# A change to a kernel

A Trainium2 kernel in raw Bass. Each change is traced through the code before it is run; then its result is given, and at the end why.

## The inputs

From the reference program:

~~~python
D_MODEL = 1024
BATCH = 1
SEQ = 256
DEPTH = 2
NORM_EPS = 1e-6
D_FF = 2816
FFN_RES_SCALE = 0.5
CONV_K = 4
SSD_HEADS = 16
SSD_HEAD_DIM = 64
SSD_WIDTH = SSD_HEADS * SSD_HEAD_DIM
SSD_GROUPS = 2
SSD_STATE = 128
SSD_CHUNK = 128
SSD_XBC = SSD_WIDTH + 2 * SSD_GROUPS * SSD_STATE
LRU_WIDTH = 1024
LRU_BLOCKS = 16
LRU_BLOCK_DIM = LRU_WIDTH // LRU_BLOCKS
LRU_C = 8.0
HYB_IN = SSD_WIDTH + SSD_XBC + SSD_HEADS + LRU_WIDTH + LRU_WIDTH
HYB_SPLITS = (SSD_WIDTH,
              SSD_WIDTH + SSD_XBC,
              SSD_WIDTH + SSD_XBC + SSD_HEADS,
              SSD_WIDTH + SSD_XBC + SSD_HEADS + LRU_WIDTH)
HYB_OUT = SSD_WIDTH + LRU_WIDTH
DIFF_HEADS = 8
DIFF_HEAD_DIM = 64
DIFF_WIDTH = DIFF_HEADS * 2 * DIFF_HEAD_DIM
Q_BLOCK = 128
ROPE_THETA = 500000.0
ROT_DIM = DIFF_HEAD_DIM // 4
N_EVEN = (DEPTH + 1) // 2
N_ODD = DEPTH // 2
kernel_name = "hybrid_ssd_rglru_diffattn_macaron"
~~~

The reference program's inputs, by name, type and shape:

~~~text
x: float32 [1, 256, 1024]
norm_ff1: float32 [2, 1024]
ffn1_gate: float32 [2, 1024, 2816]
ffn1_up: float32 [2, 1024, 2816]
ffn1_down: float32 [2, 2816, 1024]
norm_mix: float32 [2, 1024]
norm_ff2: float32 [2, 1024]
ffn2_gate: float32 [2, 1024, 2816]
ffn2_up: float32 [2, 1024, 2816]
ffn2_down: float32 [2, 2816, 1024]
hyb_w_in: float32 [1, 1024, 4624]
ssd_conv_w: float32 [1, 4, 1536]
ssd_conv_b: float32 [1, 1536]
ssd_dt_bias: float32 [1, 16]
ssd_a_log: float32 [1, 16]
ssd_d: float32 [1, 16]
ssd_norm: float32 [1, 1024]
lru_conv_w: float32 [1, 4, 1024]
lru_conv_b: float32 [1, 1024]
lru_w_ra: float32 [1, 16, 64, 64]
lru_b_ra: float32 [1, 1024]
lru_w_ix: float32 [1, 16, 64, 64]
lru_b_ix: float32 [1, 1024]
lru_lambda: float32 [1, 1024]
hyb_w_out: float32 [1, 2048, 1024]
dif_w_qkv: float32 [1, 1024, 3072]
dif_lq1: float32 [1, 64]
dif_lk1: float32 [1, 64]
dif_lq2: float32 [1, 64]
dif_lk2: float32 [1, 64]
dif_subln: float32 [1, 128]
dif_w_o: float32 [1, 1024, 1024]
final_norm: float32 [1024]
~~~

## The kernel

This version passes the check below. Parts that the changes do not touch are left out, as marked.

~~~python
import math
from contextlib import ExitStack
import numpy as np
import concourse.bass as bass
from concourse import mybir
P = 128
D, T, FF = 1024, 256, 2816
DT, FT = D // P, FF // P
TC = T // P
F32, F32R, BF16 = mybir.dt.float32, mybir.dt.float32r, mybir.dt.bfloat16
ALU, ACT, AX = mybir.AluOpType, mybir.ActivationFunctionType, mybir.AxisListType.X
EPS = 1e-6
# ... lines 13 to 19 left out
NX, NL = XBC // P, LW // P
# ... lines 21 to 30 left out
for _name, _n in (("norm_ff1", 16), ("norm_mix", 16), ("norm_ff2", 16), ("final_norm", 8), ("ssd_conv_w", 4 * NX),
                  ("ssd_conv_b", NX), ("lru_conv_w", 4 * NL), ("lru_conv_b", NL), ("lru_b_ra", NL), ("lru_b_ix", NL),
                  ("lru_lambda", NL), ("ssd_norm", 8), ("ssd_d", 8), ("dif_subln", 1)):
# ... lines 34 to 48 left out
def trunk(nc, a, out, phases=PHASES):
    ctx = ExitStack()
    with ctx:
# ... lines 52 to 72 left out
        psum = ctx.enter_context(nc.psum_tensor("psum", [P, 8, 512], F32))
        banks = [psum[:, i, :] for i in range(8)]
# ... lines 75 to 229 left out
        def begin_hi(act, p0, k, before, ring_full=True):
# ... lines 231 to 237 left out
        def read_out(eng, pair):
# ... lines 239 to 245 left out
            elif kind == "ffn":
                eng.wait_ge(s_gu, hidden_before(n) + j + 1)
            elif kind == "hyb":
                eng.wait_ge(s_pr, j + 1)
            elif j < AH:
# ... lines 251 to 414 left out
        def ffn_tensor(pe, n, i):
# ... lines 416 to 430 left out
            def first_pair():
                hi, lo = (part.rearrange("p s (k m) -> p s k m", k=DT) for part in (whi[:, 0:2, 0:SLOT_IN], wlo[:, 0:2, 0:SLOT_IN]))
                for i, (k0, k1) in enumerate(PARTS):
# ... lines 434 to 438 left out
                    elif i == 1:
# ... lines 440 to 473 left out
        def ffn_scalar(act, n, i, before):
# ... lines 475 to 519 left out
            for e in range(DT):
# ... lines 521 to 529 left out
                if n + 1 < len(phases) and phases[n + 1][0] == "hyb":
                    if e == 3:
                        lambda_exp_of_lru(act)
                    elif e == 4:
# ... lines 534 to 540 left out
        def ffn_vector(dve, n, i, before):
# ... lines 542 to 597 left out
            for e in range(DT):
# ... lines 599 to 607 left out
                if n + 1 < len(phases) and phases[n + 1][0] == "hyb":
                    if e == 2:
                        lambda_args(dve)
                    elif e == 4:
                        lambda_u(dve)
                    elif e == 5:
# ... lines 614 to 634 left out
        s_hw = sem("s_hw")
        s_zero = sem("s_zero")
        s_wdt = sem("s_wdt")
        s_wdh = sem("s_wdh")
        s_edge = sem("s_edge")
        s_sel = sem("s_sel")
        s_pr = sem("s_pr")
        s_cv = sem("s_cv")
        s_tap = sem("s_tap")
        s_xc = sem("s_xc")
        s_dtp = sem("s_dtp")
        s_lmx = sem("s_lmx")
        s_lme = sem("s_lme")
        s_lmu = sem("s_lmu")
        s_lml = sem("s_lml")
        s_lm = sem("s_lm")
        s_hrow = sem("s_hrow")
        s_hrp = sem("s_hrp")
        s_arow = sem("s_arow")
        s_dtx = sem("s_dtx")
        s_dtt = sem("s_dtt")
        s_spx = sem("s_spx")
        s_spe = sem("s_spe")
        s_spu = sem("s_spu")
        s_spl = sem("s_spl")
        s_sp = sem("s_sp")
        s_sums = sem("s_sums")
        s_cs = sem("s_cs")
        s_cbo = sem("s_cbo")
        s_tokp = sem("s_tokp")
        s_tok = sem("s_tok")
        s_cbp = sem("s_cbp")
        s_cb = sem("s_cb")
        s_xtp = sem("s_xtp")
        s_xt = sem("s_xt")
        s_seg = sem("s_seg")
        s_er = sem("s_er")
        s_csd = sem("s_csd")
        s_csb = [sem(f"s_csb{i}") for i in range(4)]
        s_dec = sem("s_dec")
        s_m = sem("s_m")
        s_y = sem("s_y")
        s_yr = sem("s_yr")
        s_sz = sem("s_sz")
        s_yg = sem("s_yg")
        s_ysq = sem("s_ysq")
        s_ysum = sem("s_ysum")
        s_yrms = sem("s_yrms")
        s_yrb = sem("s_yrb")
        s_yn = sem("s_yn")
        s_gp = sem("s_gp")
        s_gs = sem("s_gs")
        s_ix = sem("s_ix")
        s_at = sem("s_at")
        s_v = sem("s_v")
        s_u = sem("s_u")
        s_a2 = sem("s_a2")
        s_mu = sem("s_mu")
        s_hl = sem("s_hl")
        s_gl = sem("s_gl")
        s_yb = sem("s_yb")
        s_yhi = sem("s_yhi")
        s_ylo = sem("s_ylo")
        s_bhi = sem("s_bhi")
        s_blo = sem("s_blo")
        def grid(at, n, width=T):
            return arena[:, at:at + n * width].rearrange("p (n t) -> p n t", n=n)
        xbc = grid(0, NX)
        xtok = grid(3072, TC, LW)
        sz = grid(5120, NL)
        lrw = arena[:, 7168:9216].rearrange("p (t g m) -> p t g m", t=NL, g=2)
        lx_hi = grid(9216, 4)
        lr, li, la = (grid(10240, 4), grid(7168, 4)), (grid(11264, 4), grid(8192, 4)), (grid(12288, 4), xbc[:, 8:12, :])
        pad = arena[:, 13312:13312 + 4 * (T + 3)].rearrange("p (b m t) -> p b m t", b=2, m=2)
        cbm = grid(14348, 2, 3 * P)
# ... lines 710 to 715 stand in the diff
        dt_parts = arena[0:2 * HEADS, 3584:3584 + 2 * T].rearrange("p (g t) -> p g t", g=2)
        cs = arena[0:HEADS, 16012:16268]
        erows = hid[:, 8:12, :, :].rearrange("p a b t -> p (a b t)").bitcast(F32).rearrange("p (n t) -> p n t", n=HEADS)
        csb = hid[:, 0:8, :, :].rearrange("p a b t -> p (a b) t").bitcast(F32)
        dt_rows = arena[0:HEADS, 9216:9216 + T]
        head_diag = arena[0:HEADS, 9472:9472 + 2 * HEADS].rearrange("p (k h) -> p k h", k=2)
        a_row = arena[:, 9504:9504 + HEADS]
        X_, E_, U_, L_, D_, M_, DTA, DTN = (arena[:, 9536 + 32 * k:9568 + 32 * k] for k in range(8))
        head_rows = banks[6][:, 0:2 * HEADS]
        dt_tok = banks[5][:, 2 * HEADS:4 * HEADS]
        tok = small[:, 0:80]
        sum_tok = banks[5][:, 4 * HEADS:7 * HEADS]
        sum_rows = banks[3][0:HEADS, 0:T]
        lam8 = small[:, 80:88]
        lt = [small[:, 88 + 8 * k:96 + 8 * k] for k in range(6)]
        arms = small[:, 136:138]
# ... lines 732 to 742 stand in the diff
            return xbc[:, 8 + t, :] if t < 4 else lx_hi[:, t - 4, :]
        CONV = [8, 9, 10, 11, 0, 1, 2, 3, 4, 5, 6, 7]
        OUT_BLOCKS = [(d, q) for q in range(2) for d in range(DT)]
        def out_sum(d):
            return banks[(5, 7, 6, 4, 2, 3, 0, 1)[d]][:, 0:T]
        def column(name, c):
            return vec[:, VEC[name] + c:VEC[name] + c + 1]
        cb_ps = psum[:, 6:8, :]
        XT_BANK = (4, 2, 7, 7)
        GATE_BANK = (3, 4, 2, 5)
        def chain(eng, semaphore):
            done = [0]
            def link(ins):
                ins.then_inc(semaphore, 1)
                done[0] += 1
                eng.wait_ge(semaphore, done[0])
            return link
        def softplus_ratio(dve, link, u, d, m):
            link(dve.tensor_scalar(d, u, -1.0, None, ALU.add))
            link(dve.tensor_scalar(m, d, 0.0, None, ALU.is_equal))
            link(dve.tensor_tensor(d, d, m, ALU.add))
            link(dve.reciprocal(d, d))
        def softplus_end(dve, link, x, e, l, d, m, out_):
            link(dve.tensor_tensor(l, l, m, ALU.add))
            link(dve.tensor_tensor(e, e, d, ALU.mult))
            link(dve.tensor_tensor(l, l, e, ALU.mult))
            link(dve.scalar_tensor_tensor(out_, x, 0.0, l, ALU.max, ALU.add))
        def lambda_args(dve):
            dve.wait_ge(s_vec, 16)
            dve.tensor_scalar(lt[0], vec[:, VEC["lru_lambda"]:VEC["lru_lambda"] + NL], -1.0, None,
                              ALU.mult).then_inc(s_lmx, 1)
        def lambda_exp_of_lru(act):
            act.wait_ge(s_lmx, 1)
            act.activation(lt[1], lt[0], ACT.Abs).then_inc(s_lme, 1)
            act.wait_ge(s_lme, 1)
            act.activation(lt[1], lt[1], ACT.Exp, scale=-1.0).then_inc(s_lme, 1)
        def lambda_u(dve):
            dve.wait_ge(s_lme, 2)
            dve.tensor_scalar(lt[2], lt[1], 1.0, None, ALU.add).then_inc(s_lmu, 1)
        def lambda_ln_of_lru(act):
            act.wait_ge(s_lmu, 1)
            act.activation(lt[3], lt[2], ACT.Ln).then_inc(s_lml, 1)
        def lambda_value_of_lru(dve):
            link = chain(dve, s_lm)
            dve.wait_ge(s_lmu, 1)
            softplus_ratio(dve, link, lt[2], lt[4], lt[5])
            dve.wait_ge(s_lml, 1)
            softplus_end(dve, link, lt[0], lt[1], lt[3], lt[4], lt[5], lam8)
            link(dve.tensor_scalar(lam8, lam8, 8.0, None, ALU.mult))
            link(dve.tensor_scalar(nlam8, lam8, -1.0, None, ALU.mult))
        def conv_tile(ct):
            if ct < NX:
                return xbc[:, CONV[ct], :], "ssd_conv", NX, CONV[ct]
            return lx(ct - NX), "lru_conv", NL, ct - NX
        def hyb_weights(pool):
            pool.memset(arena[:, 7168:9216], 0.0).then_inc(s_zero, 1)
            pool.wait_ge(s_zero, 1)
            for g, name in enumerate(("lru_w_ra", "lru_w_ix")):
                w = a[name][0].rearrange("(t q) i j -> q i t j", q=2)
                for q in range(2):
                    pool.dma_start(lrw[64 * q:64 * q + 64, :, g, 64 * q:64 * q + 64], w[q]).then_inc(s_hw, 16)
            pool.dma_start(wdt, a["hyb_w_in"][0][:, COL_DT:COL_DT + HEADS].rearrange("(k p) m -> p k m", p=P)
                           ).then_inc(s_hw, 16)
        def hyb_sync(sp, n, i):
            b = 2 * first[n]
            w_in, w_out = a["hyb_w_in"][0], a["hyb_w_out"][0]
            cols = [COL_XBC + P * t for t in CONV] + [COL_XB + P * t for t in range(NL)]
            cols += [COL_Z + P * t for t in range(NL)] + [COL_GATE + P * t for t in range(NL)]
            for j, c in enumerate(cols):
                if j == 18:
                    sp.wait_ge(s_cs, 1)
                    sp.dma_start(cs_rows[:, 0:T], cs).then_inc(s_csd, 16)
                    sp.wait_ge(s_er, 1)
                    sp.dma_start(cs_rows[:, T:T + P], dt_rows[:, 0:P]).then_inc(s_csd, 16)
                    sp.wait_ge(s_csd, 32)
                if j in (18, 20, 22, 24):
                    q = (j - 18) // 2
                    rows = cs_rows[4 * q:4 * q + 4, 0:T].unsqueeze(0).to_broadcast([P, 4, T])
                    sp.dma_start(csb[:, 4 * q:4 * q + 4, :], rows).then_inc(s_csb[q], 16)
                    rows = cs_rows[4 * q:4 * q + 4, T:T + P].unsqueeze(0).to_broadcast([P, 4, P])
                    sp.dma_start(erows[:, 4 * q:4 * q + 4, :], rows).then_inc(s_csb[q], 16)
                load(sp, b, b % RING, w_in[:, c:c + P].rearrange("(k p) m -> p k m", p=P), DT)
                b += 1
            for d, q in OUT_BLOCKS:
                load(sp, b, b % RING, w_out[q * LW:(q + 1) * LW, d * P:(d + 1) * P]
                     .rearrange("(k p) m -> p k m", p=P), DT)
                b += 1
        def hyb_tensor(pe, n, i):
            p0 = first[n]
            def dt_product():
                pe.wait_ge(s_wdt, 1)
                for k in range(DT):
                    mm = pe.matmul(banks[3][0:2 * HEADS, :], wdt_parts[:, k, :], xn[:, k, :, :],
                                   start=k == 0, stop=k == DT - 1)
                mm.then_inc(s_dtp, 1)
            def rows_of_heads():
                pe.wait_ge(s_hrow, 1)
                pe.matmul(head_rows, ones[0:HEADS, :], head_diag.rearrange("p k h -> p (k h)"), start=True,
                          stop=True).then_inc(s_hrp, 1)
            def dt_to_tokens():
                pe.wait_ge(s_dtx, 1)
                pe.wait_ge(s_sel, 1)
                for c in range(TC):
                    for g in range(2):
                        mm = pe.matmul(dt_tok[:, c * HEADS:(c + 1) * HEADS], dt_parts[:, g, c * P:(c + 1) * P], part_sum,
                                       start=g == 0, stop=g == 1)
                mm.then_inc(s_dtt, 1)
            def sums_of_dt():
                pe.wait_ge(s_sp, 10)
                for c in range(TC):
                    pe.matmul(sum_rows[:, c * P:(c + 1) * P], DTA[:, c * HEADS:(c + 1) * HEADS], tri, start=True, stop=True)
                pe.matmul(sum_tok[:, 0:2 * HEADS], tri, DTA, start=True, stop=True)
                pe.matmul(sum_tok[:, 2 * HEADS:], tri, DTN[:, 0:HEADS], start=True, stop=False)
                pe.matmul(sum_tok[:, 2 * HEADS:], ones, DTA[:, 0:HEADS], start=False, stop=True).then_inc(s_sums, 1)
            def c_dot_b():
                pe.wait_ge(s_xc, 4)
                pe.wait_ge(s_rms, n + 1)
                for g in range(2):
                    bm, cm, out_ = xbc[:, 8 + g, :], xbc[:, 10 + g, :], cb_ps[:, g, :]
                    pe.matmul(out_[:, 0:T], bm[:, 0:P], cm, start=True, stop=True)
                    mm = pe.matmul(out_[:, T:T + P], bm[:, P:T], cm[:, P:T], start=True, stop=True)
                mm.then_inc(s_cbp, 1)
            def x_to_tokens(g):
                pe.wait_ge(s_xc, 6 + 2 * g)
                if g == 2:
                    pe.wait_ge(s_cb, 1)
                    pe.wait_ge(s_cbo, 1)
                elif g == 3:
                    pe.wait_ge(s_xt, 3)
                for c in range(TC):
                    for m in range(2):
                        mm = pe.transpose(banks[XT_BANK[g]][:, (2 * c + m) * P:(2 * c + m + 1) * P],
                                          xbc[:, 2 * g + m, c * P:(c + 1) * P], ident)
                mm.then_inc(s_xtp, 1)
            def head_y(hd):
# ... lines 878 to 888 stand in the diff
                          stop=True).then_inc(s_y, 1)
            def lru_gates(t):
                if t == 0:
                    pe.wait_ge(s_hw, 80)
                pe.wait_ge(s_tap, 3 * (NX + t - t % 2) + 5 + t % 2)
                if t == 0:
                    pe.wait_ge(s_cs, 1)
                    pe.wait_ge(s_xt, 1)
                elif t == 2:
                    pe.wait_ge(s_xt, 2)
                    pe.wait_ge(s_tok, 1)
                elif t >= 4:
                    pe.wait_ge(s_gs, 2 * (t - 3))
                o = banks[GATE_BANK[t % 4]]
                pe.matmul(o[:, 0:T], lrw[:, t, 0, :], lx(t), start=True, stop=True)
                pe.matmul(o[:, T:2 * T], lrw[:, t, 1, :], lx(t), start=True, stop=True).then_inc(s_gp, 1)
            def group_sums():
                pe.wait_ge(s_gs, 2 * NL)
                for t in range(NL):
                    g = t // 4
                    if t % 2 == 0:
                        pe.wait_ge(s_ysq, t // 2 + 1)
                    mm = pe.matmul(banks[3 + g][:, 0:T], ones, sz[:, t, :], start=t % 4 == 0, stop=t % 4 == 3)
                    if t % 4 == 3:
                        mm.then_inc(s_ysum, 1)
            after = {s: [] for s in range(18)}
            middle = {s: [] for s in range(18)}
            after[0] += [rows_of_heads]
            middle[1] += [dt_product]
            after[1] += [dt_to_tokens]
            middle[5] += [sums_of_dt]
# ... lines 920 to 927 stand in the diff
            for j in range(18):
                read_out(pe, p0 + j - 2)
                for m in range(2):
                    b = 2 * (p0 + j) + m
                    for part in early_tiles(n) if j + m == 0 else (None,):
                        multiply(pe, b, b % RING, DT, xn, 0, half(p0 + j, m),
                                 need=(lambda t: pe.wait_ge(s_xlo, DT * n + t + 1)) if j + m == 0 else None, part=part)
                    for task in middle[j] if m == 0 else ():
                        task()
                if j == 0:
                    token_sums(pe, n)
                for task in after[j]:
                    task()
            def ready(t):
                pe.wait_ge(s_ylo if t < 8 else s_blo, t % 8 + 1)
            def out_block(k, part=None):
                d, q = OUT_BLOCKS[k]
                if q == 0 and d in (6, 7):
                    read_out(pe, p0 + 10 + d)
                b = 2 * (p0 + 18) + k
                multiply(pe, b, b % RING, DT, hid, 8 * q, out_sum(d), start=q == 0, stop=q == 1,
                         need=ready if d == 0 else None, part=part)
            for part in (range(0, 4), range(4, 8)):
                for k in range(2):
                    out_block(k, part)
            for k in range(2, DT):
                out_block(k)
            for part in (range(0, 4), range(4, 6), range(6, 8)):
                for k in range(DT, DT + RING):
                    out_block(k, part)
            for k in range(DT + RING, 2 * DT):
                out_block(k)
        def hyb_scalar(act, n, i, before):
            p0 = first[n]
            def conv_first(j):
                act.wait_ge(s_pr, j + 1)
                for m in range(2):
                    o, name, _, c = conv_tile(2 * j + m)
                    k3 = (NX if name == "ssd_conv" else NL) * 3
                    act.activation(o, pad[:, j % 2, m, 3:3 + T], ACT.Identity, scale=column(name + "_w", k3 + c),
                                   bias=column(name + "_b", c)).then_inc(s_cv, 1)
            def conv_silu(j):
                for m in range(2):
                    act.wait_ge(s_tap, 6 * j + 5 + m)
                    o = conv_tile(2 * j + m)[0]
                    act.activation(o, o, ACT.Silu).then_inc(s_xc, 1)
            def softplus_exp():
                act.wait_ge(s_hrp, 1)
                act.activation(a_row, head_rows[:, HEADS:], ACT.Exp).then_inc(s_arow, 1)
                act.wait_ge(s_spx, 1)
                act.activation(E_, X_, ACT.Abs).then_inc(s_spe, 1)
                act.wait_ge(s_spe, 1)
                act.activation(E_, E_, ACT.Exp, scale=-1.0).then_inc(s_spe, 1)
            def softplus_ln():
                act.wait_ge(s_spu, 1)
                act.activation(L_, U_, ACT.Ln).then_inc(s_spl, 1)
            def take_sums():
                act.wait_ge(s_sums, 1)
                act.activation(cs, sum_rows, ACT.Copy).then_inc(s_cs, 1)
                act.activation(tok[:, 2 * HEADS:], sum_tok, ACT.Copy).then_inc(s_tok, 1)
            def factors():
                act.activation(dt_rows[:, 0:P], sum_rows[:, P:T], ACT.Exp).then_inc(s_er, 1)
                act.wait_ge(s_tok, 1)
                act.activation(tok[:, 64:80], tok[:, 64:80], ACT.Exp).then_inc(s_tok, 1)
            def take_cb_off():
                act.wait_ge(s_cbp, 1)
                act.activation(cbm[:, :, P:T], cb_ps[:, :, P:T], ACT.Copy).then_inc(s_cbo, 1)
# ... lines 995 to 1002 stand in the diff
                for q in range(2):
                    hd = 2 * m + q
                    for c in range(TC):
                        act.activation(v[:, q, 2 * P * c:2 * P * c + P], csb[:, hd, c * P:(c + 1) * P], ACT.Relu, scale=-1.0,
                                       bias=tok[:, 32 + 16 * c + hd:33 + 16 * c + hd]).then_inc(s_seg, 1)
                act.wait_ge(s_seg, 4 * m + 4)
                d = diagonal(v)
                act.activation(d, d, ACT.Exp, scale=-1.0).then_inc(s_dec, 1)
            def gates(t):
                act.wait_ge(s_gp, t + 1)
                o = banks[GATE_BANK[t % 4]]
                k = t // 4
                if t == 4:
                    act.wait_ge(s_gp, NL)
                act.activation(lr[k][:, t % 4, :], o[:, 0:T], ACT.Sigmoid, bias=column("lru_b_ra", t)).then_inc(s_gs, 1)
                act.activation(li[k][:, t % 4, :], o[:, T:2 * T], ACT.Sigmoid,
                               bias=column("lru_b_ix", t)).then_inc(s_gs, 1)
            def decay_of_lru(t):
                k = t // 4
                if t % 4 == 0:
# ... lines 1023 to 1028 stand in the diff
                act.wait_ge(s_at, 8 * k + 4)
                act.activation(lr[k][:, t % 4, :], lr[k][:, t % 4, :], ACT.Tanh, scale=lam8[:, t:t + 1]).then_inc(s_at, 1)
            def square_of_lru():
                act.wait_ge(s_ix, 2)
                act.wait_ge(s_at, 16)
                act.activation(lxb(1), la[1], ACT.Square).then_inc(s_a2, 1)
            def mult_of_lru(k):
                act.wait_ge(s_v, k + 2)
                act.activation(lr[k], lr[k], ACT.Sqrt, scale=SQRT_UP).then_inc(s_mu, 1)
            def silu_z(k):
                act.wait_ge(s_pr, 12 + 2 * k)
                v = sz[:, 4 * k:4 * k + 4, :]
                act.activation(v, v, ACT.Silu).then_inc(s_sz, 1)
            def gelu(k):
                act.wait_ge(s_pr, 15 + k)
                v = gate_of(k)
                act.activation(v, v, ACT.Gelu_apprx_tanh).then_inc(s_gl, 1)
            def square_y(k):
                act.wait_ge(s_yg, k + 1)
                act.activation(sz[:, 2 * k:2 * k + 2, :], xbc[:, 2 * k:2 * k + 2, :], ACT.Square).then_inc(s_ysq, 1)
            def lru_hi(k):
                act.wait_ge(s_yb, k + 1)
                for m in range(2):
                    act.activation(hid[:, 8 + 2 * k + m, 0, :], gate_of(k)[:, m, :], ACT.Copy).then_inc(s_bhi, 1)
            def group_rms(g):
                act.wait_ge(s_ysum, g + 1)
                act.activation(ygr[:, g, :], banks[3 + g][:, 0:T], ACT.Sqrt, scale=1.0 / 512,
                               bias=eps[:, 0:1]).then_inc(s_yrms, 1)
            def convert_hi_half(j, m):
                b = 2 * (p0 + j) + m
                split_hi(act, b, b % RING, DT, b // RING)
            def y_hi(t):
                act.wait_ge(s_yn, t + 1)
                act.activation(hid[:, t, 0, :], xbc[:, t, :], ACT.Copy).then_inc(s_yhi, 1)
            todo = {s: [] for s in range(26)}
            todo[4] += [softplus_ln]
            for j in range(10):
                todo[j + 2] += [lambda j=j: conv_first(j)]
            todo[3] += [softplus_exp]
            todo[7] += [take_cb_off]
            for j in range(6):
                todo[max(j + 3, 4)] += [lambda j=j: conv_silu(j)]
            todo[6] += [take_sums]
            todo[6] += [factors]
            for m in range(8):
                todo[8 + m] += [lambda m=m: decay(m)]
            todo[12] += [lambda t=t: gates(t) for t in range(4)]
            todo[13] += [lambda t=t: decay_of_lru(t) for t in range(4)] + [lambda t=t: tanh_of_lru(t) for t in range(4)]
            todo[14] += [lambda t=t: gates(t) for t in range(4, 8)]
            todo[15] += [lambda: convert_hi_half(16, 0), lambda: silu_z(0), lambda: silu_z(1), lambda: convert_hi_half(16, 1)]
            todo[16] += [lambda: square_y(0), lambda: square_y(1), lambda: square_y(2)]
            todo[16] += [lambda: convert_hi_half(17, 0), lambda: square_y(3), lambda: convert_hi_half(17, 1)]
            todo[17] += [lambda: group_rms(0), lambda: group_rms(1)] + [lambda t=t: y_hi(t) for t in range(4)]
            todo[17] += [lambda: convert_hi_half(18, 0), lambda: convert_hi_half(18, 1), lambda: mult_of_lru(0)]
            todo[18] += [lambda t=t: y_hi(t) for t in range(4, NL)]
            todo[19] += [lambda t=t: decay_of_lru(t) for t in range(4, 8)]
            todo[19] += [lambda: convert_hi_half(20, 0), lambda: convert_hi_half(20, 1)]
            todo[19] += [lambda t=t: tanh_of_lru(t) for t in range(4, 8)] + [square_of_lru]
            todo[20] += [lambda: mult_of_lru(1)]
            todo[21] += [lambda k=k: gelu(k) for k in range(4)]
            todo[21] += [lambda: convert_hi_half(22, 0), lambda: lru_hi(0), lambda: lru_hi(1)]
            todo[22] += [lambda: convert_hi_half(22, 1), lambda: convert_hi_half(23, 0), lambda: convert_hi_half(23, 1)]
            todo[23] += [lambda: lru_hi(2), lambda: lru_hi(3)]
            begin_hi(act, p0, DT, before)
            for s in range(24):
                if s == 1:
                    token_rms(act, n)
                if s >= 2 and s not in (16, 17, 18, 20, 22, 23):
                    convert_hi(act, p0 + s, DT)
                for task in todo[s]:
                    task()
            def left(d):
                def work(split):
                    split()
                    residual_hi(act, n + 1, d)
# ... lines 1104 to 1113 left out
        def hyb_vector(dve, n, i, before):
# ... lines 1115 to 1119 left out
            def conv_taps(j):
                for k in (2, 1, 0):
                    for m in range(2):
# ... lines 1123 to 1125 left out
                        if k == 2:
                            dve.wait_ge(s_cv, 2 * j + m + 1)
                        else:
                            dve.wait_ge(s_tap, 6 * j + 2 * (2 - k) + m - 1)
                        dve.scalar_tensor_tensor(o, pad[:, j % 2, m, k:k + T], column(name + "_w", k * step + c), o,
                                                 ALU.mult, ALU.add).then_inc(s_tap, 1)
            def conv_edges():
                dve.memset(pad[:, :, :, 0:3], 0.0).then_inc(s_edge, 1)
            def dt_weights():
                dve.wait_ge(s_hw, 80)
                dve.wait_ge(s_blk, 2 * p0)
                top, rest = (wdt_parts[:, :, HEADS * g:HEADS * g + HEADS] for g in range(2))
                dve.tensor_copy(top, wdt).then_inc(s_wdh, 1)
                dve.wait_ge(s_wdh, 1)
                dve.tensor_tensor(rest, wdt, top.bitcast(F32), ALU.subtract).then_inc(s_wdt, 1)
            def diagonals_of_heads():
                dve.wait_ge(s_const, 32)
                dve.tensor_tensor(head_diag, ident[0:HEADS, 0:HEADS].unsqueeze(1).to_broadcast([HEADS, 2, HEADS]),
                                  heads[:, 0:2].unsqueeze(2).to_broadcast([HEADS, 2, HEADS]), ALU.mult).then_inc(s_hrow, 1)
                dve.tensor_tensor(part_sum, ident[0:2 * HEADS, 0:HEADS], ident[0:2 * HEADS, HEADS:2 * HEADS],
                                  ALU.add).then_inc(s_sel, 1)
            def scaled_dt():
                dve.wait_ge(s_dtp, 1)
                dve.tensor_tensor(dt_parts, banks[3][0:2 * HEADS, :].rearrange("p (g t) -> p g t", g=2),
                                  rb[0:2 * HEADS, :].unsqueeze(1).to_broadcast([2 * HEADS, 2, T]),
                                  ALU.mult).then_inc(s_dtx, 1)
            def by_head(v):
                return v.rearrange("p (c h) -> p c h", c=TC)
            def softplus_args():
                dve.wait_ge(s_dtt, 1)
                dve.wait_ge(s_arow, 1)
                dve.tensor_copy(D_[:, 0:HEADS], head_rows[:, 0:HEADS]).then_inc(s_hrow, 1)
                dve.wait_ge(s_hrow, 2)
                dve.tensor_tensor(by_head(X_), by_head(dt_tok), D_[:, 0:HEADS].unsqueeze(1).to_broadcast([P, TC, HEADS]),
                                  ALU.add).then_inc(s_spx, 1)
            def softplus_u():
                dve.wait_ge(s_spe, 2)
                dve.tensor_scalar(U_, E_, 1.0, None, ALU.add).then_inc(s_spu, 1)
                dve.wait_ge(s_spu, 1)
            def steps_of_dt():
                softplus_ratio(dve, link, U_, D_, M_)
                dve.wait_ge(s_spl, 1)
                softplus_end(dve, link, X_, E_, L_, D_, M_, tok[:, 0:2 * HEADS])
                link(dve.tensor_tensor(by_head(DTN), by_head(tok[:, 0:2 * HEADS]),
                                       a_row.unsqueeze(1).to_broadcast([P, TC, HEADS]), ALU.mult))
                dve.tensor_scalar(DTA, DTN, -1.0, None, ALU.mult).then_inc(s_sp, 1)
            def take_cb():
                dve.wait_ge(s_cbp, 1)
                dve.wait_ge(s_cbo, 1)
                blocks = cb_ps[:, :, 0:3 * P].rearrange("p g (c t) -> p g c t", c=3)[:, :, 0:3:2, :]
                dst = cbm.rearrange("p g (c t) -> p g c t", c=3)[:, :, 0:3:2, :]
                dve.tensor_tensor(dst, blocks, tri.unsqueeze(1).unsqueeze(1).to_broadcast([P, 2, 2, P]),
                                  ALU.mult).then_inc(s_cb, 1)
            def take_x(g):
                dve.wait_ge(s_xtp, g + 1)
                src = banks[XT_BANK[g]][:, :].rearrange("p (c q e) -> p c q e", c=TC, q=4)
                dts = tok[:, 0:32].rearrange("p (c q) -> p c q", c=TC)[:, :, 4 * g:4 * g + 4]
                dst = xtok[:, :, 4 * g * HD:(4 * g + 4) * HD].rearrange("p c (q e) -> p c q e", q=4)
                dve.tensor_tensor(dst, src, dts.unsqueeze(3).to_broadcast([P, TC, 4, HD]), ALU.mult).then_inc(s_xt, 1)
            def decay_products(m):
                dve.wait_ge(s_dec, m + 1)
                if m == 0:
                    dve.wait_ge(s_cb, 1)
                    dve.wait_ge(s_cbo, 1)
                    dve.wait_ge(s_tok, 2)
                dve.wait_ge(s_csb[m // 2], 32)
                v, c = seg_pair(m), cbm[:, m // 4, :]
                d = diagonal(v)
                both_ = c.rearrange("p (c t) -> p c t", c=3)[:, 0:3:2, :].unsqueeze(1).to_broadcast([P, 2, 2, P])
                dve.tensor_tensor(d, d, both_, ALU.mult).then_inc(s_m, 1)
                for q in range(2):
                    hd = 2 * m + q
                    dve.scalar_tensor_tensor(v[:, q, P:T], erows[:, hd, :], tok[:, 64 + hd:65 + hd], c[:, P:T], ALU.mult,
                                             ALU.mult).then_inc(s_m, 1)
            def convert_lo_half(j, m):
# ... lines 1201 to 1208 stand in the diff
                dve.tensor_tensor(li[k], li[k], lxb(k), ALU.mult).then_inc(s_ix, 1)
            def gate_y(k):
                dve.wait_ge(s_sz, k // 2 + 1)
                dve.wait_ge(s_yr, 2 * k + 2)
                y = xbc[:, 2 * k:2 * k + 2, :]
                dve.tensor_tensor(y, y, sz[:, 2 * k:2 * k + 2, :], ALU.mult).then_inc(s_yg, 1)
            def lru_mult2(k):
                dve.wait_ge(s_at, 8 * k + 8)
                dve.wait_ge(s_ix, k + 1)
                t = lxb(k)
                if k == 0:
                    dve.tensor_tensor(t, la[k], la[k], ALU.mult).then_inc(s_v, 1)
                    dve.wait_ge(s_v, 1)
                else:
                    dve.wait_ge(s_a2, 1)
                dve.scalar_tensor_tensor(lr[k], t, 1.0, lr[k], ALU.add, ALU.mult).then_inc(s_v, 1)
            def lru_in(k):
                dve.wait_ge(s_mu, k + 1)
                dve.scalar_tensor_tensor(li[k], lr[k], SQRT_UP ** -0.5, li[k], ALU.mult, ALU.mult).then_inc(s_u, 1)
            def lru_scan(tiles):
                k = tiles[0] // 4
                dve.wait_ge(s_u, k + 1)
                for t in tiles:
                    dve.tensor_tensor_scan(lr[k][:, t % 4, :], la[k][:, t % 4, :], li[k][:, t % 4, :], 0.0, ALU.mult,
                                           ALU.add).then_inc(s_hl, 1)
            def gate_scaled(k):
                scaled(14 + k, gate_of(k))
            def lru_out(k):
                dve.wait_ge(s_gl, k + 1)
                dve.wait_ge(s_hl, 2 * k + 2)
                v = gate_of(k)
                dve.tensor_tensor(v, v, lr[k // 2][:, 2 * (k % 2):2 * (k % 2) + 2, :], ALU.mult).then_inc(s_yb, 1)
            def lru_lo(k):
                dve.wait_ge(s_yb, k + 1)
                for m in range(2):
                    dve.wait_ge(s_bhi, 2 * k + m + 1)
                    t = 8 + 2 * k + m
                    dve.tensor_tensor(hid[:, t, 1, :], gate_of(k)[:, m, :], hid[:, t, 0, :].bitcast(F32),
                                      ALU.subtract).then_inc(s_blo, 1)
            def y_rrms(g):
                dve.wait_ge(s_yrms, g + 1)
                reciprocal_of_rows(dve, ygr[:, g, :], ygr[:, g, :], sz[:, 2 + g, :], tok[:, 8 * g:8 * g + 8], s_yrb)
            def y_norm(t):
                if t % 4 == 0:
                    dve.wait_ge(s_yrb, t // 4 + 1)
                dve.wait_ge(s_yg, t // 2 + 1)
                dve.scalar_tensor_tensor(xbc[:, t, :], xbc[:, t, :], column("ssd_norm", t), ygr[:, t // 4, :], ALU.mult,
                                         ALU.mult).then_inc(s_yn, 1)
            def y_lo(t):
                dve.wait_ge(s_yn, t + 1)
                dve.wait_ge(s_yhi, t + 1)
                dve.tensor_tensor(hid[:, t, 1, :], xbc[:, t, :], hid[:, t, 0, :].bitcast(F32),
                                  ALU.subtract).then_inc(s_ylo, 1)
            todo = {s: [] for s in range(26)}
            first_work = {s: [] for s in range(26)}
            first_work[3] += [softplus_args]
            todo[4] += [steps_of_dt]
            todo[7] += [take_cb]
            todo[8] += [lambda: take_x(0)]
            todo[9] += [lambda: take_x(1)]
            for j in range(10):
                todo[j + 2] += [lambda j=j: conv_taps(j)]
            todo[2] += [scaled_dt]
            todo[3] += [softplus_u]
# ... lines 1273 to 1279 stand in the diff
            todo[14] += [lambda: lru_mult2(0)]
            todo[15] += [lambda: lru_ix(1)]
            first_work[16] += [lambda: convert_lo_half(16, 0)] + [lambda k=k: gate_y(k) for k in range(3)]
            first_work[16] += [lambda: convert_lo_half(16, 1)]
            first_work[17] += [lambda: gate_y(3)]
            first_work[18] += [lambda: y_rrms(0), lambda: y_norm(0)]
            for t in range(1, 4):
                first_work[18] += [lambda t=t: y_norm(t), lambda t=t: y_lo(t - 1)]
            first_work[18] += [lambda: y_lo(3), lambda: y_rrms(1)]
            todo[18] += [lambda: y_norm(4)]
            for t in range(5, NL):
                todo[18] += [lambda t=t: y_norm(t), lambda t=t: y_lo(t - 1)]
            todo[18] += [lambda: y_lo(NL - 1)]
            first_work[19] += [lambda: lru_in(0)]
            todo[19] += [lambda: lru_scan(range(0, 4))]
            todo[20] += [lambda: lru_mult2(1), lambda: lru_in(1)]
            todo[21] += [lambda: lru_scan(range(4, 6)), lambda: lru_out(0), lambda: lru_out(1)]
            todo[21] += [lambda: convert_lo_half(22, 0), lambda: lru_lo(0), lambda: lru_lo(1)]
            todo[21] += [lambda: convert_lo_half(22, 1), lambda: convert_lo_half(23, 0), lambda: lru_out(2)]
            todo[22] += [lambda: convert_lo_half(23, 1), lambda: lru_lo(2)]
            todo[22] += [lambda: lru_scan(range(6, 8)), lambda: lru_out(3), lambda: lru_lo(3)]
            def read_pair(j):
                if j < 10:
                    scaled(j, pad[:, j % 2, :, 3:3 + T])
                elif j < 14:
                    scaled(j, sz[:, 2 * (j - 10):2 * (j - 10) + 2, :])
                else:
                    gate_scaled(j - 14)
            conv_edges()
            diagonals_of_heads()
            begin_lo(dve, p0, DT, before)
            dt_weights()
            for s in range(1, 24):
                if s == 1:
                    token_scale(dve, n)
                    continue
                if s < 20:
                    read_pair(s - 2)
                for task in first_work[s]:
                    task()
                if s not in (16, 22, 23):
                    convert_lo(dve, p0 + s, DT)
                for task in todo[s]:
                    task()
            def left(d):
                def work(split):
                    dve.wait_ge(s_blk, 2 * (p0 + 18) + OUT_BLOCKS.index((d, 1)) + 1)
                    add_residual(dve, n, d, out_sum(d), 1.0)
                    split()
                    residual_lo(dve, n + 1, d)
                return work
            def last(split):
                for d in (DT - 2, DT - 1):
                    dve.wait_ge(s_blk, 2 * (p0 + 18) + OUT_BLOCKS.index((d, 1)) + 1)
                    add_residual(dve, n, d, out_sum(d), 1.0)
                for d in (DT - 2, DT - 1):
                    residual_lo(dve, n + 1, d)
                split()
            for d in range(4):
                b = 2 * (p0 + 24) + d
                left(d)(lambda: split_lo(dve, b, b % RING, DT))
            return [left(4), left(5), last, plain]
        def lxb(k):
            return xbc[:, 8:12, :] if k == 0 else lx_hi[:, :, :]
        s_lamin = sem("s_lamin")
        s_lam = sem("s_lam")
        s_lamp = sem("s_lamp")
        s_lame = sem("s_lame")
        s_mask = sem("s_mask")
        s_t1 = sem("s_t1")
        s_qraw = sem("s_qraw")
        s_rbt = sem("s_rbt")
        s_rtok = sem("s_rtok")
        s_rope = sem("s_rope")
        s_qt = [sem(f"s_qt{i}") for i in range(2)]
# ... lines 1355 to 1438 left out
        def att_tensor(pe, n, i):
# ... lines 1440 to 1466 left out
            def outputs(i):
# ... lines 1468 to 1471 left out
                elif i < 3:
# ... lines 1473 to 1492 left out
            after = {s: [] for s in range(12)}
            after[1] += [lambda_sums]
            after[3] += [scale_to_tokens]
            for t in range(AH - 1):
                after[t + 4] += [lambda t=t: weights_turned(t)]
            for t in range(AH):
                after[t + 2] += [lambda t=t: scores(t)]
            for j in range(AH):
# ... lines 1501 to 1508 left out
                for task in after[j]:
# ... lines 1510 to 1531 left out
            for task in after[8]:
# ... lines 1533 to 1535 left out
            for task in after[9]:
# ... lines 1537 to 1540 left out
            for task in after[10]:
# ... lines 1542 to 1548 left out
            def out_block(k, part=None):
                b = 2 * (p0 + 12) + k
                if part is None or part[0] == 0:
                    if k == 2:
                        pe.wait_ge(s_olo, 2)
                    elif k == 3:
# ... lines 1555 to 1667 left out
        def att_vector(dve, n, i, before):
# ... lines 1669 to 1698 left out
            def masked_scores(t):
# ... lines 1700 to 1702 left out
                elif t >= 2:
# ... lines 1704 to 1859 left out
def tables():
# ... lines 1861 to 1867 left out
    hd, rot = 64, 16
# ... lines 1869 to 1872 left out
    for c in range(P // hd):
        for r in range(half):
            lo, hi = c * hd + r, c * hd + half + r
# ... lines 1876 to 1881 left out
def kernel(**inputs):
# ... lines 1883 to 1890 left out
    rows += [_np.repeat(x["ssd_d"].reshape(-1), HD).reshape(-1, P), x["dif_subln"].reshape(-1, P)]
    arrays = {
        "xT": _np.ascontiguousarray(x["x"][0].T),
        "vec": _np.ascontiguousarray(_np.concatenate(rows, axis=0).T),
        "heads": _np.ascontiguousarray(_np.stack([x[k][0] for k in ("ssd_dt_bias", "ssd_a_log", "ssd_d")], axis=1)),
# ... lines 1896 to 1907 left out
~~~

## The check

Each version is built for the chip and then run in the instruction-level simulator with its race detector on. The run must end, and the outputs must be finite and agree with the reference within bounds. A version can fail by a data race, a semaphore race, a deadlock, NaN or inf, wrong values, a read of memory that it has not written, or a refusal by the build. The simulator fills memory that was never written with NaN and refuses most reads of bytes that still belong to an earlier tile.

## Change 1, to the kernel above

~~~diff
--- before.py
+++ after.py
@@ -710,6 +710,7 @@
         seg = grid(15116, 2, 3 * P)
         seg_z = grid(6400, 2, 3 * P)
         seg_p = grid(13312, 2, 3 * P)
+        seg_a = grid(12288, 2, 3 * P)
         wdt = arena[:, 15884:16012].rearrange("p (k m) -> p k m", k=DT)
         wdt_parts = hid[:, 12, 0, :].rearrange("p (k m) -> p k m", k=DT)
         part_sum = arena[0:2 * HEADS, 3328:3328 + HEADS]
@@ -732,11 +733,13 @@
         ygr = sz[:, 0:2, :]
         ident, tri = cst("ident"), cst("tri")
         def seg_pair(m):
-            return seg if m % 2 == 0 else seg_z if m < 4 else seg_p
+            return (seg, seg_z, seg_a, seg_z, seg, seg_p, seg, seg_p)[m]
         def diagonal(v):
             return v.rearrange("p q (c t) -> p q c t", c=3)[:, :, 0:3:2, :]
         def seg_of(hd):
             return seg_pair(hd // 2)[:, hd % 2, :]
+        def y_bank(t):
+            return banks[6][:, (t % 2) * T:(t % 2 + 1) * T]
         def gate_of(k):
             return xtok[:, k % 2, 512 * (k // 2):512 * (k // 2) + 512].rearrange("p (m t) -> p m t", m=2)
         def lx(t):
@@ -878,11 +881,11 @@
                 t, q = hd // 2, hd % 2
                 pe.wait_ge(s_m, 3 * t + 3)
                 pe.wait_ge(s_xt, t // 2 + 1)
-                if t and q == 0:
+                if hd == 0:
+                    pe.wait_ge(s_cbo, 1)
+                elif hd % 4 == 0:
                     pe.wait_ge(s_yr, t)
-                elif t == 0:
-                    pe.wait_ge(s_cbo, 1)
-                o = banks[6][64 * q:64 * q + 64, :]
+                o = y_bank(t)[64 * q:64 * q + 64, :]
                 v = seg_of(hd)
                 pe.matmul(o[:, 0:T], xtok[:, 0, HD * hd:HD * hd + HD], v[:, 0:T], start=True, stop=False)
                 pe.matmul(o[:, P:T], xtok[:, 1, HD * hd:HD * hd + HD], v[:, T:3 * P], start=False,
@@ -920,8 +923,8 @@
             after[5] += [c_dot_b]
             for g, s in enumerate((6, 7, 10, 12)):
                 after[s] += [lambda g=g: x_to_tokens(g)]
-            for m in range(8):
-                after[8 + m] += [lambda m=m: head_y(2 * m), lambda m=m: head_y(2 * m + 1)]
+            for k in range(4):
+                after[9 + 2 * k] += [lambda hd=hd: head_y(hd) for hd in range(4 * k, 4 * k + 4)]
             for k, s in enumerate((9, 10, 12, 13)):
                 after[s] += [lambda k=k: lru_gates(2 * k), lambda k=k: lru_gates(2 * k + 1)]
             after[16] += [group_sums]
@@ -995,8 +998,8 @@
             def decay(m):
                 act.wait_ge(s_csb[m // 2], 32)
                 act.wait_ge(s_tok, 1)
-                if m >= 2:
-                    act.wait_ge(s_y, 2 * m - 2)
+                if m in (3, 4, 6, 7):
+                    act.wait_ge(s_y, {3: 4, 4: 2, 6: 10, 7: 12}[m])
                 if m == 5:
                     act.wait_ge(s_tap, 3 * (NX + NL))
                 v = seg_pair(m)
@@ -1023,6 +1026,8 @@
                     act.wait_ge(s_gs, 8 * k + 8)
                     if k == 1:
                         act.wait_ge(s_v, 2)
+                    else:
+                        act.wait_ge(s_y, 6)
                 act.activation(la[k][:, t % 4, :], lr[k][:, t % 4, :], ACT.Exp, scale=nlam8[:, t:t + 1]).then_inc(s_at, 1)
             def tanh_of_lru(t):
                 k = t // 4
@@ -1201,8 +1206,8 @@
                 b = 2 * (p0 + j) + m
                 split_lo(dve, b, b % RING, DT)
             def take_y(t):
-                dve.wait_ge(s_y, 2 * t + 2)
-                dve.scalar_tensor_tensor(xbc[:, t, :], xbc[:, t, :], column("ssd_d", t), banks[6][:, 0:T], ALU.mult,
+                dve.wait_ge(s_y, 4 * (t // 2) + 4)
+                dve.scalar_tensor_tensor(xbc[:, t, :], xbc[:, t, :], column("ssd_d", t), y_bank(t), ALU.mult,
                                          ALU.add).then_inc(s_yr, 1)
             def lru_ix(k):
                 dve.wait_ge(s_gs, 8 * k + 8)
@@ -1273,7 +1278,7 @@
             for m in range(8):
                 first_work[9 + m] += [lambda m=m: decay_products(m)]
             for m in range(8):
-                first_work[10 + m] += [lambda m=m: take_y(m)]
+                first_work[11 + m - m % 2] += [lambda m=m: take_y(m)]
             first_work[12] += [lambda: take_x(2)]
             first_work[14] += [lambda: take_x(3)]
             todo[13] += [lambda: lru_ix(0)]
~~~

### Trace

1. The hunks, in order.
 - `seg_a = grid(12288, 2, 3 * P)`: a new view, arena columns 12288 to 13056.
 - `seg_pair(m)`: the buffers become seg, seg_z, seg_a, seg_z, seg, seg_p, seg, seg_p. A new `y_bank(t)` names the halves of bank 6 by t % 2.
 - `head_y`: the waits become s_cbo at hd 0 and s_yr at hd 4, 8, 12; the output goes to `y_bank(t)`.
 - The heads run four at a time in after[9], [11], [13], [15].
 - `decay`: s_y waits only for m = 3, 4, 6, 7 (4, 2, 10, 12).
 - `decay_of_lru`: s_y >= 6 at t = 0.
 - `take_y`: waits s_y >= 4*(t//2)+4 and reads `y_bank(t)`.
 - take_y is placed in first_work[11], [13], [15], [17], two in each.

2. Does each reuse of a segment buffer wait for its last readers? One tensor queue issues the heads in order, and head hd brings s_y to hd+1.
 - m=3 reuses seg_z after m=1 (heads 2, 3): needs 4, has 4.
 - m=4 reuses seg after m=0 (heads 0, 1): needs 2, has 2.
 - m=6 reuses seg after m=4 (heads 8, 9): needs 10, has 10.
 - m=7 reuses seg_p after m=5 (heads 10, 11): needs 12, has 12.
 - m=0, 1, 2, 5 are first uses.
 The vector engine writes the middle block `v[:, q, P:T]` only after `dve.wait_ge(s_dec, m + 1)`, and s_dec follows the scalar engine's s_y wait, so those writes are covered too.

3. First uses. seg_p spans 13312 to 14080, over `pad` (13312 to 14348). decay(5) keeps `act.wait_ge(s_tap, 3 * (NX + NL))`, 60 for NX=12 and NL=8: all ten pairs times three taps times two tiles. The last readers of `pad` are done, and the first tap of each tile waited on s_cv, so the scalar engine's `conv_first` reads are done as well. Dropping the old s_y wait of 8 for m=5 loses nothing, because no head read seg_p earlier.

4. seg_a spans 12288 to 13056. What else lies there? li[0] is 11264 to 12288 and ends at its start; `pad` begins at 13312; the softplus scratch is 9536 to 9792. Only la[0], 12288 to 13312, overlaps. It is first written by `decay_of_lru(0)` in scalar slot 13, behind the new s_y >= 6, which means heads 0 to 5 are done. Heads 4 and 5 are the readers of m=2, and they waited on s_m >= 9, so the vector writes are ordered as well. The wait stands only at t % 4 == 0; t = 1, 2, 3 follow on the same queue. Use of the arena by the preceding phase is in lines left out; by decay(2) the scalar engine has passed s_tok and s_csb, deep in this phase.

5. seg_z spans 6400 to 7168, which is sz tiles 5 to 7. read_pair(12) in vector slot 14 writes tiles 4 and 5. take_y(2) in first_work[13] waits s_y >= 8, so heads 6 and 7, the last readers of seg_z, are done. Closed.

6. `gate_of(k)` lies over xtok. read_pair(14) and read_pair(15), slots 16 and 17, overwrite the columns of heads 0 to 7 in chunks 0 and 1; s_y >= 8 was met in slot 13. read_pair(16) in slot 18 overwrites heads 8 to 15; take_y(6) in slot 17 waits s_y >= 16. Closed.

7. Bank 6. Can the vector engine read one half while TensorE writes the other? The Trainium skill's PSUM page says two engines on one bank and quadrant collide even at disjoint columns. take_y(0) and take_y(1) wait s_y >= 4; head 4 waits s_yr >= 2, which both have incremented. For k=3, head 12 waits s_yr >= 6, and take_y(6) waits 16. Reads and writes alternate strictly. At head 0 the cb reads of bank 6 must be over: s_cbo is waited directly, and s_m >= 3 follows `dve.wait_ge(s_cb, 1)` in decay_products(0).

8. Accumulation. The same page says a first matmul clears the bits of the whole bank over its quadrants, not the data. Head 2 (t=1, q=0) clears the bits of head 0's quadrants, but head 0's pair of matmuls is already complete. Inside a head, start=True covers 256 columns and the second matmul adds on `o[:, P:T]`, whose bits are set; nothing comes between. `y_bank(t)[64*q:64*q+64, :]` is 64 by 256, so both slices fit. Finished values survive later clears.

9. Bank 6 later: out_sum(2) is bank 6. group_sums waits on s_ysq up to 4, which needs s_yg 4, which needs `dve.wait_ge(s_yr, 2 * k + 2)` = 8. All take_y reads precede it.

10. Does take_y overwrite xbc tiles still needed? x_to_tokens(g) reads tiles 2g and 2g+1; the heads wait s_xt >= t//2+1, and take_x followed s_xtp. For t=5 that gives s_xt >= 3. Closed.

11. Deadlock, first trip. After[9] on TensorE: heads 2 and 3 need s_m 6, decay_products(1), vector slot 10. That slot needs product 8 and decay(1) of scalar slot 9; neither needs TensorE past product 9. Vector slot 11 then needs product 9, decay(2) (no s_y wait) and s_y 4, all available.

12. Middle trips. After[11]: heads 6 and 7 need s_m 12, vector slot 12, hence decay(3) in scalar slot 11 with s_y 4, and s_yr 2 from slot 11. take_x(2) in slot 12 needs the turn in after[10]. Scalar slot 13 runs decay(5) before decay_of_lru's s_y 6, which after[11] supplies. After[13]: heads 10 and 11 need decay_products(5) in slot 14, which needs decay(5); s_yr 4 comes from slot 13. Scalar slot 14: decay(6) needs s_y 10, which heads 8 and 9 supply from decay_products(4) in slot 13; gates(4) needs s_gp 8, at the end of after[13]. No cycle.

13. Last trip. Scalar slot 15: decay(7) needs s_y 12 and stands before the half conversions and silu_z. Vector slot 15: take_y(4) and take_y(5) need s_y 12. After[15]: heads 14 and 15 need s_m 24, decay_products(7), first in first_work[16], ahead of that slot's conversions; s_yr 6 is from slot 15. gate_y(2) in slot 16 needs s_yr 6. gate_y(3) is appended to first_work[17] after both take_y. Ring waits are in left-out lines; in the printed order no new wait asks for TensorE past a product that needs the same slot's later conversions.

14. Weighing. Each reuse count equals its need, bank 6 alternates with no overlap, and the stage order has no cycle. The riskiest new access is seg_a beneath la[0], closed by `act.wait_ge(s_y, 6)`; next is the shared bank 6, closed by `pe.wait_ge(s_yr, t)` at hd % 4 == 0 together with take_y's wait on four heads. The left-out prior use of arena 12288 is the remaining doubt. The forecast is a pass.

Verdict before the run: it passes the check (chance of passing: 93 in 100).

### Result

The version passed the check. It also gave the right result on a Trainium2 chip.

## Why change 1 passed

A near version failed with a data race:

~~~text
PsumBankConflict: PSUM bank conflict (core 0): DVE READ(psum) and the earlier PE WRITE(psum) both use PSUM bank 6, partitions 0-31, and nothing orders them: the earlier instruction is PE instruction #1592 and engine DVE is only synchronized with PE instructions through #1590.
Prior Instruction I-1681 :  PE Matmult out=[dt.float32@psum_set+3456:[[4096, 64], [1, 128]]] in=[dt.float32@arena_set+6656:[[16272, 128], [1, 128]], dt.float32@arena_set+4224:[[16272, 128], [1, 64]]] start_tensor_calc=False stop_tensor_calc=True tile_size=(128, 64) tile_position=(0, 0)  update:S[s_y]++1
[cut]
~~~

From that version to this one:

~~~diff
--- before.py
+++ after.py
@@ -1207,5 +1207,5 @@
                 split_lo(dve, b, b % RING, DT)
             def take_y(t):
-                dve.wait_ge(s_y, 2 * t + 2)
+                dve.wait_ge(s_y, 4 * (t // 2) + 4)
                 dve.scalar_tensor_tensor(xbc[:, t, :], xbc[:, t, :], column("ssd_d", t), y_bank(t), ALU.mult,
                                          ALU.add).then_inc(s_yr, 1)
~~~

The riskiest place is bank 6. `y_bank(t)` puts tiles 2k and 2k+1 in the two halves of one bank, and `head_y` now waits on `s_yr` only at every fourth head. Four heads therefore write the bank with no read required between them. The Trainium skill's PSUM page says two engines on one bank and quadrant collide even at disjoint columns, so the order must cover the bank.

`take_y` supplies it with `dve.wait_ge(s_y, 4 * (t // 2) + 4)`: 4, 8, 12, 16 for the four pairs. Back the other way, `pe.wait_ge(s_yr, t)` at heads 4, 8 and 12 waits for 2, 4 and 6 reads.

The near version kept `2 * t + 2`, so `take_y(0)` started at `s_y` 2. Its message names a PE write at `psum_set+3456`, which is 6·512 + 256 + 128: columns `P:T` of `y_bank(1)`. The weights at `arena_set+4224` are 3072 + 1024 + 128, head 2 of chunk 1. DVE was synchronized only through #1590, while the write is #1592. The pair is thus head 2's second matmul and, very likely, `take_y(0)` reading the other half.

The kernel before the change could use `2 * t + 2`, because the first head of each next tile waited `s_yr` at t.

The trace in hindsight. The forecast was right. Step 7 decided it: it asked whether VectorE could read one half of bank 6 while TensorE writes the other, and closed that with the waits of 4 and 16 on `s_y` and of 2 and 6 on `s_yr`. The near version's failure turns on the first of these, the wait of 4 on `s_y` before `take_y(0)`; the `s_yr` waits are the same in both versions. Step 14 ranked bank 6 second among the risks, yet it is where the near version failed. The doubts left by step 4 about the preceding phase's use of the arena and by step 13 about ring waits rested on left-out lines; the simulator run reported neither a race nor a deadlock there, and the chip run gave the right result.

To carry over. When two outputs are packed into halves of one PSUM bank and the writer's waits are thinned to one per group, check that every read of either half waits for the whole group's writes, since the conflict goes by bank and quadrant, not by columns.
